# A change to a kernel

A Trainium2 kernel in raw Bass. Each change is traced through the code before it is run; then its result is given, and at the end why.

## The inputs

From the reference program:

~~~python
D_MODEL = 1024
BATCH = 1
SEQ = 1024
DEPTH = 1
EXPAND = 2
D_INNER = EXPAND * D_MODEL
D_CONV = D_INNER // 2
D_RET = D_INNER - D_CONV
RET_HEADS = 4
RET_QK_DIM = 256
RET_V_DIM = D_RET // RET_HEADS
CONV_WIDTH = 31
CHUNK = 128
ROPE_BASE = 10000.0
NORM_EPS = 1e-6
N_IN = 3 * D_CONV + 2 * RET_HEADS * RET_QK_DIM + 2 * D_RET
_first_inputs = first_inputs
_narrow_inputs = first_inputs
CHUNK_2 = 64
D_MIX = D_MODEL
HEAD_DIM = 64
GROUP_W = D_MIX // 4
A_GROUPS = GROUP_W // HEAD_DIM
A_BLOCK = 128
B_HEADS = GROUP_W // HEAD_DIM
B_PREV_CHUNKS = 8
B_BAND = (B_PREV_CHUNKS + 1) * CHUNK_2
REL_CLIP = 128
C_HEADS = GROUP_W // HEAD_DIM
IDX_HEADS = 8
IDX_DIM = 64
TOPK_MAX = 256
Q_BLOCK = 128
T5_BUCKETS = 32
T5_MAX_DIST = 128
N_MEM = 256
M_HEADS = GROUP_W // HEAD_DIM
DEEPNORM_ALPHA = (2 * DEPTH) ** 0.25
DEEPNORM_BETA = (8 * DEPTH) ** -0.25
LN_EPS = 1e-5
D_IN = sum(SPLITS)
_first_inputs_2 = second_inputs
_narrow_inputs_2 = second_inputs
CHUNK_3 = 64
D_FF = 2816
def setup_inputs(seed=0):
    out = dict(first_inputs(seed))
    for name, value in second_inputs(seed + 1).items():
        if name != "x":
            out[name + "_2"] = value
    for name, value in third_inputs(seed + 2).items():
        if name != "x":
            out[name + "_3"] = value
    return out
def setup_inputs(seed=0):
    import zlib
    import numpy as np
    out = dict(_drawn_inputs(seed))
    spreads = {}
    factors = {}
    for name, (base, spread) in spreads.items():
        noise = np.random.default_rng([zlib.crc32(name.encode()), seed]).standard_normal(out[name].shape)
        drawn = base * np.exp(spread * noise) if base else spread * noise
        out[name] = __import__('jax').numpy.asarray(drawn.astype(out[name].dtype))
    for name, factor in factors.items():
        out[name] = (out[name] * factor).astype(out[name].dtype)
    return out
~~~

## The kernel

This version passes the check below. Parts that the changes do not touch are left out, as marked.

~~~python
from contextlib import ExitStack
import numpy as np
import concourse.bass as bass
from concourse import mybir
F32 = mybir.dt.float32
F32R = mybir.dt.float32r
I32 = mybir.dt.int32
ACT = mybir.ActivationFunctionType
ALU = mybir.AluOpType
AXX = mybir.AxisListType.X
P = 128
S = 1024
D = 1024
KT = D // P
TT = S // P
HALF = 512
CONV_W = 31
PAD = CONV_W - 1
HEADS = 4
# ... lines 20 to 42 left out
class Count:
    def __init__(self, eng, sem):
        self.eng, self.sem, self.n = eng, sem, 0
    def then(self, ins):
        self.n += 1
        ins.then_inc(self.sem, 1)
        self.eng.wait_ge(self.sem, self.n)
    def mark(self, ins):
        self.n += 1
        ins.then_inc(self.sem, 1)
    def settle(self):
        self.eng.wait_ge(self.sem, self.n)
def bcast(ap, offset, n, reps=P):
    return bass.AP(ap.tensor, offset, [[0, reps], [1, n]])
def build(nc, a, out):
    top = ExitStack()
    held = []
    def sem(name):
        held.append(nc.alloc_semaphore(name))
        return held[-1]
    def clear_semaphores(keep=()):
        nc.clear_and_free_semaphores([s for s in held if not any(s is k for k in keep)])
        nc.all_engine_barrier()
        held[:] = list(keep)
    def at(kb, name, shape, dt=F32):
        size = 4 * int(np.prod(shape[1:]))
        assert kb * 1024 + size <= 206 * 1024, (name, kb, size)
        return nc.alloc_sbuf_tensor_at(name, shape, dt, offset=17 * 1024 + int(kb * 1024))
    with top:
# ... lines 72 to 77 left out
        ones_col = at(4.1875, "ones_col", [P, 1])
# ... lines 79 to 87 left out
        def first_tiles(sp, src, first, ready):
            for s in range(2):
                sp.dma_start(wt[:, s, :, :], src[first + s, :, :].rearrange("p (k c) -> p k c", k=KT))\
                    .then_inc(ready[s], 16)
# ... lines 92 to 115 left out
        with nc.Block() as block:
            @block.sync
            def _(sp):
# ... lines 119 to 127 left out
            def _(act):
# ... lines 129 to 148 left out
            def _(dve):
                chain = Count(dve, dve1)
# ... lines 151 to 184 left out
            def _(pe):
# ... lines 186 to 206 left out
        clear_semaphores(keep=glu_w)
# ... lines 208 to 236 left out
        def products(bank, w, x, k, n_k, first=True, last=True):
            nc.tensor.matmul(bank, w[0], x[0], start=(first and k == 0), stop=False)
            nc.tensor.matmul(bank, w[0], x[1], start=False, stop=False)
            return nc.tensor.matmul(bank, w[1], x[0], start=False, stop=(last and k == n_k - 1))
        def multiply_split(pe, parts, rhs, n, split, done, free, base, evac_base, pairs=(0, 1)):
# ... lines 242 to 250 left out
        w_parts = (at(185, "w_hi", [P, 2, KT, P], F32R), at(193, "w_lo", [P, 2, KT, P], F32R))
# ... lines 252 to 298 left out
        def first_sync(sp):
            for n in range(2, N_JOBS):
                sp.wait_ge(job_lo, n - 1)
                if is_row(n):
                    m = n - V0
                    src = a["w_v1"][:, m % KT, m // KT * HALF:(m // KT + 1) * HALF]
                else:
                    t, i = tile_of(n)
                    src = t[i, :, :]
# ... lines 308 to 357 left out
        def first_scalar(act):
# ... lines 359 to 373 left out
            for n in range(N_JOBS):
# ... lines 375 to 390 left out
                elif n < G0:
                    m = n - V0
                    if m % KT == KT - 1:
                        for t in range(TT):
                            act.wait_ge(v_mm, m // KT * TT + t + 1)
                            nc.scalar.activation(v[:, t, m // KT * HALF:(m // KT + 1) * HALF],
                                                 pair[t // 2][:, t % 2, :], ACT.Copy).then_inc(evac, 1)
# ... lines 398 to 422 left out
        def first_vector(dve):
# ... lines 424 to 447 left out
            def center():
                dve.wait_ge(mu_mm, 1)
                for k in range(KT):
                    nc.vector.tensor_tensor(cT[:, k, :], cT[:, k, :], flat(pair[2]), ALU.subtract).then_inc(cent_ok, 1)
# ... lines 452 to 465 left out
            def rotate(i):
# ... lines 467 to 477 left out
                nc.vector.tensor_tensor(x1, x1, rot2[:], ALU.subtract).then_inc(rot_step, 1)
                dve.wait_ge(rot_step, i * 6 + 4)
                nc.vector.tensor_tensor(x2, x2, rot1[:], ALU.add).then_inc(rot_step, 1)
            def low_part(n):
                dve.wait_ge(job_hi, n + 1)
                nc.vector.tensor_tensor(slot_view(w_parts[1], n), slot_view(wt, n),
                                        slot_view(w_parts[0], n).bitcast(F32), ALU.subtract).then_inc(job_lo, 1)
# ... lines 485 to 665 left out
        def ret_scalar(act):
# ... lines 667 to 673 left out
            def decays(c):
                act.wait_ge(kt_mm, c + 1)
                for h in range(HEADS):
                    nc.scalar.activation(kd[:, h, :], pair[0][:, h // 2, h % 2 * RET_DK:(h % 2 + 1) * RET_DK],
                                         ACT.Copy, scale=dec[:, HEADS + h:HEADS + h + 1]).then_inc(kd_ok, 1)
            def point_high(j):
# ... lines 680 to 682 left out
                nc.scalar.activation(whole(pw_parts[0], j % 2), whole(wt, j % 2), ACT.Copy).then_inc(pw_hi, 1)
            decays(0)
            act.wait_ge(act_ok, KT)
            for c in range(TT):
# ... lines 687 to 694 left out
                if 1 <= c <= 4:
                    for k in (2 * c - 2, 2 * c - 1):
                        nc.scalar.activation(c_hi[:, k, :], cT[:, k, :], ACT.Copy).then_inc(c_hi_ok, 1)
# ... lines 698 to 703 left out
        def ret_vector(dve):
            chain = Count(dve, ret_dve)
# ... lines 706 to 711 left out
            def point_low(j):
                dve.wait_ge(pw_hi, j + 1)
                nc.vector.tensor_tensor(whole(pw_parts[1], j % 2), whole(wt, j % 2),
                                        whole(pw_parts[0], j % 2).bitcast(F32), ALU.subtract).then_inc(pw_lo, 1)
# ... lines 716 to 718 left out
            for c in range(TT):
# ... lines 720 to 746 left out
                if 1 <= c <= 4:
                    for k in (2 * c - 2, 2 * c - 1):
                        dve.wait_ge(c_hi_ok, k + 1)
                        nc.vector.tensor_tensor(c_lo[:, k, :], cT[:, k, :], c_hi[:, k, :].bitcast(F32),
                                                ALU.subtract).then_inc(c_lo_ok, 1)
# ... lines 752 to 763 left out
        def ret_gpsimd(pool):
            for c in range(TT):
                pool.wait_ge(ot_ok, KT * (c + 1))
                pool.wait_ge(gate_in, 16 * (c + 1))
                y = yrT[:, :, c * P:(c + 1) * P]
# ... lines 769 to 775 stand in the diff
                                                     sem(tag + "_mm"), sem(tag + "_resok"))
            norm_in, norm_sd, h_ok, tr_mm, tr_ok, h_out = (sem(tag + "_var"), sem(tag + "_sd"), sem(tag + "_h"),
                                                           sem(tag + "_tr"), sem(tag + "_trok"), sem(tag + "_hout"))
            own, rms_sq, lo_ok = sem(tag + "_dve"), sem(tag + "_sq"), sem(tag + "_lo")
            part_hi, part_lo = sem(tag + "_part_hi"), sem(tag + "_part_lo")
            parts = isinstance(hT, tuple)
            st = small[:, 0:12]
            mv_, sd, rv, sq_, rr = small[:, 12:14], small[:, 14:15], small[:, 15:16], small[:, 16:17], small[:, 17:18]
# ... lines 784 to 794 stand in the diff
                    sp.wait_ge(h_ok, t + 1)
                    sp.dma_start(dst[t * P:(t + 1) * P, :], xt[:, t % ring, :]).then_inc(h_out, 16)
# ... lines 797 to 802 left out
            def run_tensor(pe, tail=()):
# ... lines 804 to 809 left out
                                                   xt[:, t % ring, k * P:(k + 1) * P], ident[:])
                    last.then_inc(tr_mm, 1)
# ... lines 812 to 827 stand in the diff
                    for t in range(2):
                        for h in range(2):
# ... lines 830 to 835 stand in the diff
                        for n, k in enumerate(w_order):
                            last = product(n, k, t, h)
# ... lines 838 to 851 left out
            def evacuate(act, t):
                act.wait_ge(tr_mm, t + 1)
# ... lines 854 to 870 stand in the diff
                    if first_norm:
                        act.wait_ge(res_ok, t + 1)
# ... lines 873 to 879 left out
                if hT is not None:
                    evacuate(act, TT - 1)
# ... lines 882 to 894 stand in the diff
                    nc.vector.tensor_tensor(hT[1][:, :, t * P:(t + 1) * P],
                                            flat(pair[2]).rearrange("p (k s) -> p k s", s=P),
                                            hT[0][:, :, t * P:(t + 1) * P].bitcast(F32),
                                            ALU.subtract).then_inc(lo_ok, 1)
                for t in range(TT):
# ... lines 900 to 903 left out
                    if first_norm:
                        if t:
                            dve.wait_ge(rms_sq, t)
                        chain.then(nc.vector.tensor_tensor(tmp[:], y_, first_norm[0][:], ALU.mult))
                        nc.vector.tensor_tensor(x_, x_, tmp[:], ALU.add).then_inc(res_ok, 1)
                        dve.wait_ge(norm_sd, 2 * t + 1)
                        chain.then(nc.vector.reciprocal(rr, sd))
                        chain.then(nc.vector.scalar_tensor_tensor(x_, x_, rr, first_norm[1][:], ALU.mult, ALU.mult))
                    else:
                        nc.vector.scalar_tensor_tensor(x_, x_, alpha, y_, ALU.mult, ALU.add).then_inc(res_ok, 1)
                        dve.wait_ge(res_ok, t + 1)
                        if bias:
                            chain.then(nc.vector.tensor_tensor(x_, x_, bias[0][:], ALU.add))
                    for h in range(2):
                        chain.mark(nc.vector.bn_stats(st[:, 6 * h:6 * h + 6], x_[:, h * HALF:(h + 1) * HALF]))
                    chain.settle()
                    nc.vector.bn_aggr(mv_, st).then_inc(norm_in, 1)
                    dve.wait_ge(norm_in, t + 1)
                    chain.then(nc.vector.scalar_tensor_tensor(x_, x_, mv_[:, 0:1], g_bc[:], ALU.subtract, ALU.mult))
                    dve.wait_ge(norm_sd, n_norms * (t + 1))
                    chain.then(nc.vector.reciprocal(rv, sd))
                    nc.vector.scalar_tensor_tensor(x_, x_, rv, b_bc[:], ALU.mult, ALU.add).then_inc(h_ok, 1)
                    if t and parts:
                        low_part(t - 1)
# ... lines 928 to 933 stand in the diff
        lg_bc = at(161, "lg_bc", [P, D])
        lb_bc = at(165, "lb_bc", [P, D])
        xo = [at(kb, f"xo{i}", [P, D]) for i, kb in enumerate((169, 173, 177))]
# ... lines 937 to 948 left out
        set_ok, vec_in, x_hi_ok, wo_hi_ok, x_lo_ok, wo_lo_ok, wo_used = (sem("o1_" + x) for x in (
# ... lines 950 to 961 left out
        def x_parts(k):
            return yc_parts if k < KT else yr_parts
        at_low = [0]
        def out_lows(dve, upto):
            for n in range(at_low[0], min(upto, N_STEPS)):
                k = K_ORDER[n % NK]
                dve.wait_ge(wo_hi_ok, n + 1)
                nc.vector.tensor_tensor(wo_parts[1][:, n % 2, :], wo_raw[:, n % 2, :],
                                        wo_parts[0][:, n % 2, :].bitcast(F32), ALU.subtract).then_inc(wo_lo_ok, 1)
                if n < NK:
                    x = x_parts(k)
                    dve.wait_ge(x_hi_ok, n + 1)
                    nc.vector.tensor_tensor(x[1][:, k % KT, :], (ycT if k < KT else yrT)[:, k % KT, :],
                                            x[0][:, k % KT, :].bitcast(F32), ALU.subtract).then_inc(x_lo_ok, 1)
            at_low[0] = max(at_low[0], min(upto, N_STEPS))
        def out_sync(sp):
# ... lines 978 to 983 left out
            def store(t):
                sp.wait_ge(h_ok, t + 1)
                sp.dma_start(h2[t * P:(t + 1) * P, :], xo[t % 3][:]).then_inc(h2_out[t % 3], 16)
# ... lines 987 to 992 left out
            for to, src in ((lg_bc, a["ln_in_g"]), (lb_bc, a["ln_in_b"]), (fg_bc, a["final_g"])):
                sp.dma_start(to[:], bcast(src, 0, D)).then_inc(vec_in, 16)
# ... lines 995 to 1012 left out
            sp.dma_start(b_row[:], bcast(a["b_row2"], 0, N_R2)).then_inc(b_in, 16)
# ... lines 1014 to 1065 left out
        def out_scalar(act):
            at_high = [0]
            def highs(upto):
                for n in range(at_high[0], min(upto, N_STEPS)):
# ... lines 1070 to 1077 left out
                    nc.scalar.activation(wo_parts[0][:, n % 2, :], wo_raw[:, n % 2, :], ACT.Copy).then_inc(wo_hi_ok, 1)
                    if n < NK:
                        nc.scalar.activation(x_parts(k)[0][:, k % KT, :], (ycT if k < KT else yrT)[:, k % KT, :],
                                             ACT.Copy).then_inc(x_hi_ok, 1)
                at_high[0] = max(at_high[0], min(upto, N_STEPS))
            def evacuate(t):
                act.wait_ge(tr_mm, t + 1)
                nc.scalar.activation(h2_parts[0][:, :, t * P:(t + 1) * P], flat(pair[1]).rearrange("p (k s) -> p k s", s=P),
                                     ACT.Copy).then_inc(tr_ok, 1)
# ... lines 1087 to 1114 left out
        def out_vector(dve):
# ... lines 1116 to 1123 left out
            def normalize(j, t):
# ... lines 1125 to 1127 left out
                for h in range(2):
                    nc.vector.bn_stats(st1[:, j, 6 * h:6 * h + 6], xo[j][:, h * HALF:(h + 1) * HALF]).then_inc(bn_ok, 1)
# ... lines 1130 to 1139 left out
            def low_part(t):
                dve.wait_ge(tr_ok, t + 1)
                nc.vector.tensor_tensor(h2_parts[1][:, :, t * P:(t + 1) * P],
                                        flat(pair[1]).rearrange("p (k s) -> p k s", s=P),
                                        h2_parts[0][:, :, t * P:(t + 1) * P].bitcast(F32),
                                        ALU.subtract).then_inc(h2_lo_ok, 1)
# ... lines 1146 to 1148 left out
            for g, tokens in enumerate(O_GROUPS):
# ... lines 1150 to 1163 left out
                if g == 0:
                    dve.wait_ge(vec_in, 48)
# ... lines 1166 to 1232 left out
        mixedT = at(52, "mixedT", [P, KT, S])
# ... lines 1234 to 1237 left out
        a_in, a_gelu, a_sd, a_mv, a_v_ok, a_mm, a_own, ws_ok, a_mul, a_mixed = (sem(x) for x in (
# ... lines 1239 to 1249 left out
        def channel_high(act, n):
# ... lines 1251 to 1253 left out
            nc.scalar.activation(ch_hi_of(n)[:], ch_raw[n % 3], ACT.Copy).then_inc(ch_hi, 1)
# ... lines 1255 to 1268 left out
        def mix_sync(sp):
# ... lines 1270 to 1281 left out
            sp.dma_start(a_g_bc[:], bcast(a["a_ln_g"], 0, MEM)).then_inc(a_in, 16)
            sp.dma_start(a_b_bc[:], bcast(a["a_ln_b"], 0, MEM)).then_inc(a_in, 16)
# ... lines 1284 to 1287 left out
        def mix_gpsimd(pool):
            for n in range(N_CH):
                pool.wait_ge(ch_hi, n + 1)
                nc.gpsimd.tensor_tensor(ch_part_lo[n % 3][:], ch_raw[n % 3], ch_hi_of(n)[:].bitcast(F32),
                                        ALU.subtract).then_inc(ch_lo, 1)
            pool.wait_ge(ch_mm, N_CH)
            for c in range(2):
# ... lines 1295 to 1300 stand in the diff
            return (NR0, N_R2) if n else (0, NR0)
        def mix_tensor(pe):
            def row_projection(step, n):
                c0, c1 = row_columns(n)
                pe.wait_ge(row_lo, step + 1)
                for t in range(TT):
# ... lines 1307 to 1309 left out
                    bank = row_bank(j)[:, 0:c1 - c0]
                    for k in range(KT):
                        last = products(bank, [x[:, k, t * P:(t + 1) * P] for x in h2_parts],
# ... lines 1313 to 1386 left out
        def mix_scalar(act):
            def row_high(step, n):
                act.wait_ge(wr_in, 16 * (step + 1))
                nc.scalar.activation(w_row[n][0][:], w_row[n][1][:], ACT.Copy).then_inc(row_hi, 1)
# ... lines 1391 to 1421 left out
            for m in range(2):
                act.wait_ge(memT_mm, m + 1)
                nc.scalar.activation(memT[:, :, m * P:(m + 1) * P],
                                     flat(pair[1 + m]).rearrange("p (k s) -> p k s", s=P), ACT.Copy).then_inc(memT_ok, 1)
            for i in range(4):
                act.wait_ge(kv_mm, i + 1)
                nc.scalar.activation((kmT if i < 2 else vm)[:, i % 2, :], pair[1 + i // 2][:, i % 2, 0:MEM],
                                     ACT.Copy).then_inc(kv_ok, 1)
# ... lines 1430 to 1442 left out
        def mix_vector(dve):
            chain = Count(dve, a_own)
            ROWS_AT = [2, 4, 5, 6, 7, 9, 10, 11]
            def row_low(step, n):
                dve.wait_ge(row_hi, step + 1)
                nc.vector.tensor_tensor(w_row[n][2][:], w_row[n][1][:], w_row[n][0][:].bitcast(F32),
                                        ALU.subtract).then_inc(row_lo, 1)
# ... lines 1450 to 1525 left out
            nc.vector.tensor_scalar(thr, found, TOPK - 0.5, 1.0, ALU.is_ge, ALU.subtract).then_inc(thr_ok, 1)
# ... lines 1527 to 1556 left out
        def tie_operation(dve, n):
# ... lines 1558 to 1563 left out
            elif i == 1:
                nc.vector.tensor_tensor_scan(out=x, data0=ones_col[:].broadcast_to([P, (t + 1) * P]), data1=x, initial=0.0,
                                             op0=ALU.mult, op1=ALU.add).then_inc(tie_step, 1)
            elif i == 2:
                nc.vector.tensor_scalar(x, x, room, None, ALU.is_le).then_inc(tie_step, 1)
            elif i == 3:
                nc.vector.scalar_tensor_tensor(x, sc, least, x, ALU.is_ge, ALU.mult).then_inc(tie_step, 1)
            elif i == 4:
                nc.vector.scalar_tensor_tensor(sc, sc, least, x, ALU.is_gt, ALU.max).then_inc(tie_step, 1)
            else:
                nc.vector.tensor_scalar(sc, sc, 1.0, -NEG, ALU.subtract, ALU.mult).then_inc(tie_step, 1)
# ... lines 1575 to 1580 stand in the diff
        gated_rep = at(179, "gated_rep", [P, 2, P])
        def chan_keys(name):
# ... lines 1583 to 1614 left out
        at_bias = [sem(f"at_bias{i}") for i in range(2)]
        at_c, atsc_mm, drained, maxed, sc_max, ex_ok = (sem("at_" + x) for x in (
# ... lines 1617 to 1623 stand in the diff
            return pair[3][:, m % 2, P:2 * P]
        def score_banks(n):
            if width(n) > HALF:
# ... lines 1627 to 1631 left out
        def score_view(n, hh):
            b = score_banks(n)
            return flat(pair[hh])[:, b[0] * HALF:b[0] * HALF + width(n)]
        def attend_sync(sp):
            sp.wait_ge(ch_mm, N_CH)
            sp.dma_start(bias_b[1][:], a["bias_b"][:, 2:4, :]).then_inc(at_bias[1], 16)
            sp.dma_start(bias_b[0][:], a["bias_b"][:, 0:2, :]).then_inc(at_bias[0], 16)
# ... lines 1639 to 1646 stand in the diff
                first, _ = g["span"](t)
                before = free_when(n)
# ... lines 1649 to 1653 left out
                for c0 in range(0, width(n), HALF):
                    w = min(HALF, width(n) - c0)
                    for hh in range(2):
                        r = 64 * hh
                        last = nc.tensor.matmul(pair[hh][:, score_banks(n)[c0 // HALF], 0:w],
                                                chT[g["q"] + p][r:r + 64, t * P:(t + 1) * P],
                                                g["keys"](2 * p + hh)[:, first * P + c0:first * P + c0 + w],
# ... lines 1661 to 1663 left out
            def transposes(n):
                for u in units_of[n]:
                    _, hh, k0, count = units[u]
# ... lines 1667 to 1674 left out
            def values(n):
                g, t, p = at_items[n]
                first, tiles = g["span"](t)
# ... lines 1678 to 1698 left out
        def attend_scalar(act):
# ... lines 1700 to 1708 left out
            def copies(n, hh):
                for u in units_of[n]:
                    _, h_, k0, count = units[u]
# ... lines 1712 to 1716 left out
                    nc.scalar.activation(at_items[n][0]["pt"][:, n % 2 * 2 + hh, k0 * P:(k0 + count) * P],
                                         t_bank[u % 2][:, 0:count * P], ACT.Copy).then_inc(pt_ok, 1)
# ... lines 1719 to 1724 left out
        def attend_vector(dve):
# ... lines 1726 to 1751 left out
            def reciprocals(n):
# ... lines 1753 to 1758 left out
                nc.vector.tensor_copy(sums_rep[:, n % 2, :, :], rsum[:, at0:at0 + 2].rearrange(
                    "p (h o) -> p h o", o=1).broadcast_to([P, 2, 64])).then_inc(rs_ok, 1)
# ... lines 1761 to 1790 left out
        with nc.Block() as block:
            @block.sync
            def _(sp):
# ... lines 1794 to 1799 left out
            def _(pe):
# ... lines 1801 to 1806 left out
            def _(act):
# ... lines 1808 to 1813 left out
            def _(dve):
# ... lines 1815 to 1818 left out
                attend_vector(dve)
            @block.gpsimd
# ... lines 1821 to 1827 stand in the diff
        N_WIN = sum(4 + w.bit_length() - 1 for w in POOL_WINDOWS)
        def w3_tile(n):
            return a["w_ch3"][P3_ORDER[n], :, :]
        def first_of_third(sp):
            for n in range(2):
# ... lines 1833 to 1847 stand in the diff
        pool_inv = at(15, "pool_inv", [P, 4, 16])
        pool_w = at(13, "pool_w", [P, 4, P])
        lbs = at(4.25, "lbs", [P, 8, 4])
        p3_raw = [wt[:, 0, :, :], wt[:, 1, :, :], at(116, "p3_raw", [P, KT, P])[:]]
        p3_lo = [at(kb, f"p3_lo{i}", [P, KT, P], F32R)[:] for i, kb in enumerate((5, 9, 116))]
        p3_hi_at = [at(kb, f"p3_hi{i}", [P, KT, P], F32R)[:] for i, kb in enumerate((120, 124, 48, 148))]
        second_mm, second_stored = second_out[4:]
# ... lines 1855 to 1860 left out
        N_DEC, N_QE = 4, 3
        dec_e = at(152, "dec_e", [P, N_DEC, S])
# ... lines 1863 to 1874 stand in the diff
        items = [(h, kind) for h in range(HEADS) for kind in kinds]
        N_ITEM3, FIRST_WINDOW = len(items), 7
        def upto(n, which):
            return sum(which(kind) for _, kind in items[:max(0, n + 1)])
# ... lines 1879 to 1886 left out
        def items_in(w):
            first = PER_TILE * (w - FIRST_WINDOW) + LOOK
            return [n for n in range(first, first + PER_TILE) if 0 <= n < N_ITEM3]
# ... lines 1890 to 1897 left out
        def half_slot3(x, n):
            flat_x = x.rearrange("p k c -> p (k c)")
            return flat_x if n < N_T3 else flat_x[:, 0:HALF]
# ... lines 1901 to 1904 left out
        diff_ok, abs_ok, exp_ok, qe_ok, ke_ok, lv_mm, merged, rows_ok = (sem(x) for x in (
            "diff_ok", "abs_ok", "exp_ok", "qe_ok", "ke_ok", "lv_mm", "merged", "rows_ok"))
# ... lines 1907 to 1913 stand in the diff
        with nc.Block() as block:
            @block.sync
            def _(sp):
                second_out[0](sp)
                sp.wait_ge(second_mm, TT)
                for n in range(2, N_J3):
                    if n >= 3:
                        sp.wait_ge(tile3_mm, n - 2)
                    src = w3_tile(n).rearrange("p (k c) -> p k c", k=KT) if n < N_T3 else a["w_i3"][:, n - N_T3, :]
                    sp.dma_start(p3_raw[n % 3] if n < N_T3 else raw_slot(n), src).then_inc(p3_w[n % 3], 16)
                sp.wait_ge(i_mm, TT)
                for k in (0, 2):
                    sp.dma_start(w_o3[:, k:k + 2, :], a["w_out3"][:, k:k + 2, :]).then_inc(wo3_early, 16)
            @block.gpsimd
            def _(pool):
                def low(n):
                    pool.wait_ge(w3_hi, n + 1)
                    nc.gpsimd.tensor_tensor(half_slot3(p3_lo[n % 3], n), raw_slot(n),
                                            half_slot3(p3_hi(n), n).bitcast(F32), ALU.subtract).then_inc(w3_lo, 1)
# ... lines 1933 to 1941 left out
                low(0)
                low(1)
# ... lines 1944 to 1947 left out
                for w in range(N_T3):
                    if w:
                        low(w + 1)
                    for n in items_in(w):
# ... lines 1952 to 1957 stand in the diff
                    h, kind = items[n]
                    if not has_mm(kind):
                        return
                    bank = pair[2 + n % 2]
# ... lines 1962 to 2032 left out
                def pooled(g):
                    if g:
                        pe.wait_ge(pool_ok, g)
# ... lines 2036 to 2065 left out
            def _(act):
                def high(n):
# ... lines 2068 to 2072 left out
                    nc.scalar.activation(half_slot3(p3_hi(n), n), raw_slot(n), ACT.Copy).then_inc(w3_hi, 1)
# ... lines 2074 to 2088 left out
                def rows(n):
# ... lines 2090 to 2092 left out
                    nc.scalar.activation(decay(n), flat(pair[2 + n % 2]), ACT.Copy).then_inc(rows_ok, 1)
# ... lines 2094 to 2099 left out
                for w in range(N_T3):
# ... lines 2101 to 2113 left out
                    nc.scalar.activation(p3[:, P3_ORDER[w], :], flat(p3_pair(w)),
                                         (ACT.Copy, ACT.Silu, ACT.Sigmoid, ACT.Silu)[P3_ORDER[w] // 4]).then_inc(p3_out, 1)
# ... lines 2116 to 2118 left out
                for i, t in enumerate(I_ORDER):
                    if t % 2 == 0:
                        act.wait_ge(i_mm, i + 1)
                        nc.scalar.activation(vi[:, t, :], pair[t // 2][:, t % 2, :], ACT.Copy).then_inc(i_out, 1)
                for c in range(TT):
# ... lines 2124 to 2132 left out
                    if c < 4:
                        act.wait_ge(pool_mm, c + 1)
                        nc.scalar.activation(y3T[:, c, :], flat(pair[3]), ACT.Copy,
                                             scale=col("pool_scale", c)).then_inc(pool_ok, 1)
            @block.vector
            def _(dve):
                second_out[3](dve)
                own = Count(dve, lb_dve)
# ... lines 2141 to 2188 left out
                def difference(n):
# ... lines 2190 to 2198 left out
                    nc.vector.tensor_tensor(e, b, b[:, :, m - 1:m].broadcast_to([P, S // size, size]),
                                            ALU.subtract).then_inc(diff_ok, 1)
                def queries_decayed(n):
# ... lines 2202 to 2204 left out
                    q, e, to = queries(n), dec_e[:, n % N_DEC, :], queries(n)
                    if is_level(kind):
                        q, e = halves(q, kind)[:, :, 1, :], halves(e, kind)[:, :, 1, :]
                        to = qe[:, n % N_QE, :].rearrange("p (c m) -> p c m", m=1 << kind)
# ... lines 2209 to 2211 left out
                    nc.vector.tensor_tensor(to, q, e, ALU.mult).then_inc(qe_ok, 1)
                def merge(n):
# ... lines 2214 to 2226 left out
                    to = score[:, h, :].rearrange("p (c b t m) -> p c b t m", c=TT, t=2, m=m)[:, :, :, 1, :]
# ... lines 2228 to 2250 left out
                chain = Count(dve, own3)
# ... lines 2252 to 2260 left out
                for c in range(TT):
                    if c < TT - 1:
                        dve.wait_ge(st3_mm, c + 1)
                        dve.wait_ge(o3_mm, c + 1)
                        for h in range(HEADS):
                            nc.vector.scalar_tensor_tensor(state3[:, h, :], state3[:, h, :], elast[:, h, c:c + 1],
# ... lines 2267 to 2269 left out
                    chain.then(nc.vector.reciprocal(rs3, sd3))
                    if c:
                        dve.wait_ge(ot3_mm, c)
                    for h in range(HEADS):
                        last = nc.vector.tensor_scalar(on3[:, h, :], pair[0][:, c % 2, h * P:(h + 1) * P],
# ... lines 2275 to 2277 left out
                        gate(c - 1)
                gate(TT - 1)
# ... lines 2280 to 2292 stand in the diff
        up_first = [[at(kb, f"up_{name}{i}", [P, KT, P], F32R)[:] for kb, name in pl]
                    for i, pl in enumerate((((156, "hi"), (80, "lo")), ((201, "hi"), (9, "lo"))))]
# ... lines 2295 to 2299 left out
        with nc.Block() as block:
            @block.sync
            def _(sp):
                third_out[0](sp)
                for n in (2, 3):
                    sp.wait_ge(*((up_split, 3) if n == 2 else (up_mm, 4)))
                    sp.dma_start(wt[:, n % 2, :, :], a["w_up"][n, :, :].rearrange("p (k c) -> p k c", k=KT))\
                        .then_inc(up_w[n % 2], 16)
                load_tiles(sp, a["w_up"], 4, 2 * FT - 4, up_w, up_split, 4)
# ... lines 2309 to 2313 left out
            def _(pool):
                pool.sem_inc(up_split, 2)
                for n in range(4):
                    w_hi, w_lo = up_first[n] if n < 2 else [x[:, n % 2, :, :] for x in up_parts]
                    pool.wait_ge(up_w[n % 2], 16 * (n // 2 + 1))
                    if n >= 2:
                        pool.wait_ge(third_mm, TT)
                    nc.gpsimd.tensor_tensor(w_hi, wt[:, n % 2, :, :], ones_col[:].rearrange(
                        "p (a b) -> p a b", b=1).broadcast_to([P, KT, P]), ALU.mult).then_inc(up_hi, 1)
                    pool.wait_ge(up_hi, n + 1)
                    nc.gpsimd.tensor_tensor(w_lo, wt[:, n % 2, :, :], w_hi.bitcast(F32), ALU.subtract).then_inc(up_split, 1)
                split_tiles(pool, up_parts, 2 * FT - 4, up_w, up_hi, up_split, up_mm, 4)
            @block.tensor
            def _(pe):
# ... lines 2328 to 2349 left out
            def _(act):
# ... lines 2351 to 2365 left out
            def _(dve):
# ... lines 2367 to 2400 left out
        with nc.Block() as block:
            @block.sync
            def _(sp):
# ... lines 2404 to 2421 left out
            def _(act):
                act.dma_start(lg_d[:], bcast(a["ln2_g"], 0, D)).then_inc(dn_vec, 16)
                act.dma_start(lb_d[:], bcast(a["ln2_b"], 0, D)).then_inc(dn_vec, 16)
                def high_parts(g, i):
                    for s in range(2):
                        act.wait_ge(dn_w[s], i * 16 + (g * FT // 2 + 1) * 16)
                        act.wait_ge(dn_used, i * 2 + (g * FT + s + 1))
                        nc.scalar.activation(dn_parts[0][:, s, :, :], wt[:, s, :, :], ACT.Copy).then_inc(dn_hi_ok, 1)
                        nc.scalar.activation(g_parts[0][:, s, :], gT[:, bass.ds(i * 2 + s, 1), g * HALF:(g + 1) * HALF]
                                             .rearrange("p o s -> p (o s)"), ACT.Copy).then_inc(dn_hi_ok, 1)
# ... lines 2432 to 2443 left out
            def _(pool):
                for g in range(2):
                    with pool.Fori(0, FT // 2) as i:
                        for s in range(2):
                            pool.wait_ge(dn_hi_ok, i * 4 + (g * 2 * FT + 2 * s + 2))
                            nc.gpsimd.tensor_tensor(dn_parts[1][:, s, :, :], wt[:, s, :, :],
                                                    dn_parts[0][:, s, :, :].bitcast(F32),
                                                    ALU.subtract).then_inc(dn_lo_ok, 1)
                            nc.gpsimd.tensor_tensor(g_parts[1][:, s, :],
# ... lines 2453 to 2455 left out
                                                    ALU.subtract).then_inc(dn_lo_ok, 1)
            @block.tensor
            def _(pe):
                pe.sem_inc(dn_used, 2)
                def steps(g, i, first, last_):
                    for s in range(2):
                        pe.wait_ge(dn_lo_ok, i * 4 + (g * 2 * FT + 2 * s + 2))
                        for t in range(NG):
                            if g and first and s == 0:
                                pe.wait_ge(dn_res, t + 1)
                            for h in range(2):
                                tok = slice(t * P, (t + 1) * P)
                                bank = pair[t][:, h, :]
# ... lines 2469 to 2487 left out
            def _(dve):
                chain = Count(dve, dn_own)
# ... lines 2490 to 2592 left out
        "w_up": tiled(x["w_up_3"][0])[up], "w_down": rows(x["w_down_3"][0]),
# ... lines 2594 to 2608 left out
~~~

## The check

Each version is built for the chip and then run in the instruction-level simulator with its race detector on. The run must end, and the outputs must be finite and agree with the reference within bounds. A version can fail by a data race, a semaphore race, a deadlock, NaN or inf, wrong values, a read of memory that it has not written, or a refusal by the build. The simulator fills memory that was never written with NaN and refuses most reads of bytes that still belong to an earlier tile.

## Change 1, to the kernel above

~~~diff
--- before.py
+++ after.py
@@ -769,7 +769,7 @@
                 nc.gpsimd.tensor_tensor(y, y, gate_c[:], ALU.mult).then_inc(gated, 1)
         def project_out(tag, lhs, w_tile, w_order, w_loads, res_src, xt, tmp, small, g_bc, b_bc, g_src, b_src, dst,
                         hT=None, alpha=None, bias=None, first_norm=None,
-                        prefetch=None, early=None, split=None):
+                        prefetch=None, split=None):
             ring = xt.shape[1]
             out_w, vec_in, res_in, out_mm, res_ok = ([sem(f"{tag}_w{i}") for i in range(len(w_loads))], sem(tag + "_vec"),
                                                      [sem(f"{tag}_res{i}") for i in range(ring)],
@@ -784,11 +784,19 @@
             vecs = [(g_bc, g_src), (b_bc, b_src)] + ([bias] if bias else []) + ([first_norm[1:]] if first_norm else [])
             n_norms = 2 if first_norm else 1
             nk = len(w_order)
+            late = [("x", 1)] + [(side, n) for n in range(2, nk) for side in "wx"] + [("x", 0)]
+            def late_parts(n):
+                return late.index(("x", n)) + 1
+            def part(j):
+                side, n = late[j]
+                k = w_order[n]
+                source = w_tile(k) if side == "w" else split["raw"][:, k, :]
+                return [split[side][i](k) for i in range(2)] + [source]
             def run_sync(sp):
+                for i, (to, src, _) in enumerate(w_loads):
+                    sp.dma_start(to, src).then_inc(out_w[i], 16)
                 for t in range(ring):
                     sp.dma_start(xt[:, t, :], res_src[t * P:(t + 1) * P, :]).then_inc(res_in[t], 16)
-                for i, (to, src, _) in enumerate(w_loads):
-                    sp.dma_start(to, src).then_inc(out_w[i], 16)
                 if prefetch:
                     prefetch(sp)
                 for t in range(TT):
@@ -812,16 +820,15 @@
                 def product(n, k, t, h):
                     bank = pair[t % 2][:, h, :]
                     if split:
-                        return products(bank, [x[:, k, t * P:(t + 1) * P] for x in split["x"]],
-                                        [w[:, k, h * HALF:(h + 1) * HALF] for w in split["w"]], n, nk)
+                        x = split["first"] if n == 0 and t < 2 else [x(k) for x in split["x"]]
+                        return products(bank, [v[:, t * P:(t + 1) * P] for v in x],
+                                        [w(k)[:, h * HALF:(h + 1) * HALF] for w in split["w"]], n, nk)
                     return nc.tensor.matmul(bank, lhs(k, t), w_tile(k)[:, h * HALF:(h + 1) * HALF],
                                             start=(n == 0), stop=(n == nk - 1))
-                if early and not split:
-                    pe.wait_ge(*early)
                 for n, k in enumerate(w_order):
-                    if split:
-                        pe.wait_ge(part_lo, 2 * n + 2)
-                    else:
+                    if split and n:
+                        pe.wait_ge(part_lo, late_parts(n))
+                    elif not split:
                         for i in range(len(w_loads)):
                             if n == w_loads[i][2]:
                                 pe.wait_ge(out_w[i], 16)
@@ -830,6 +837,8 @@
                             last = product(n, k, t, h)
                         if n == nk - 1:
                             last.then_inc(out_mm, 1)
+                if split:
+                    pe.wait_ge(part_lo, len(late))
                 for t in range(2, TT):
                     pe.wait_ge(res_ok, t - 1)
                     for h in range(2):
@@ -854,17 +863,19 @@
                 nc.scalar.activation((hT[0] if parts else hT)[:, :, t * P:(t + 1) * P],
                                      flat(pair[2]).rearrange("p (k s) -> p k s", s=P), ACT.Copy).then_inc(tr_ok, 1)
             def run_scalar(act, ahead=None):
-                for i, (to, src) in enumerate(vecs):
-                    act.dma_start(to[:], bcast(src, 0, D)).then_inc(vec_in, 16)
                 if split:
-                    act.wait_ge(*early)
-                    for n, k in enumerate(w_order):
+                    for j in range(len(late)):
                         for i in range(len(w_loads)):
-                            if n == w_loads[i][2]:
+                            if late[j] == ("w", w_loads[i][2]):
                                 act.wait_ge(out_w[i], 16)
-                        nc.scalar.activation(split["w"][0][:, k, :], w_tile(k), ACT.Copy).then_inc(part_hi, 1)
-                        nc.scalar.activation(split["x"][0][:, k, :], split["raw"][:, k, :], ACT.Copy)\
-                            .then_inc(part_hi, 1)
+                        high, _, source = part(j)
+                        nc.scalar.activation(high, source, ACT.Copy).then_inc(part_hi, 1)
+                        if j == 2:
+                            for to, src in vecs:
+                                act.dma_start(to[:], bcast(src, 0, D)).then_inc(vec_in, 16)
+                else:
+                    for to, src in vecs:
+                        act.dma_start(to[:], bcast(src, 0, D)).then_inc(vec_in, 16)
                 if ahead:
                     ahead(act)
                 for t in range(TT):
@@ -882,13 +893,10 @@
             def run_vector(dve):
                 chain = Count(dve, own)
                 if split:
-                    for n, k in enumerate(w_order):
-                        dve.wait_ge(part_hi, 2 * n + 1)
-                        nc.vector.tensor_tensor(split["w"][1][:, k, :], w_tile(k),
-                                                split["w"][0][:, k, :].bitcast(F32), ALU.subtract).then_inc(part_lo, 1)
-                        dve.wait_ge(part_hi, 2 * n + 2)
-                        nc.vector.tensor_tensor(split["x"][1][:, k, :], split["raw"][:, k, :],
-                                                split["x"][0][:, k, :].bitcast(F32), ALU.subtract).then_inc(part_lo, 1)
+                    for j in range(len(late)):
+                        high, low, source = part(j)
+                        dve.wait_ge(part_hi, j + 1)
+                        nc.vector.tensor_tensor(low, source, high.bitcast(F32), ALU.subtract).then_inc(part_lo, 1)
                 dve.wait_ge(vec_in, 16 * len(vecs))
                 def low_part(t):
                     dve.wait_ge(tr_ok, t + 1)
@@ -928,6 +936,14 @@
                 if parts:
                     low_part(TT - 1)
             return run_sync, run_tensor, run_scalar, run_vector, out_mm, h_out
+        def first_parts(pool, early, own, raw_w, w_parts, raw_x, x_parts):
+            chain = Count(pool, own)
+            ones = ones_col[:].broadcast_to([P, D])
+            for i, (raw, (high, low)) in enumerate(zip(raw_w + [raw_x], w_parts + [x_parts])):
+                if i == 0:
+                    pool.wait_ge(*early)
+                chain.then(nc.gpsimd.tensor_tensor(high, raw, ones[:, 0:raw.shape[1]], ALU.mult))
+                nc.gpsimd.tensor_tensor(low, raw, high.bitcast(F32), ALU.subtract)
         h2_parts = (at(52, "h2_hi", [P, KT, S], F32R), at(20, "h2_lo", [P, KT, S], F32R))
         h2 = nc.dram_tensor("h2", (S, D), F32, kind="Internal").ap()
         fg_bc = at(157, "fg_bc", [P, D])
@@ -1295,6 +1311,9 @@
                 pool.wait_ge(a_mul, c + 1)
                 nc.gpsimd.tensor_tensor(mixedT[:, c, :], chT[chan("a_u", c)][:], chT[chan("a_g", c)][:],
                                         ALU.mult).then_inc(a_mixed, 1)
+            pool.wait_ge(a_mixed, 2)
+            first_parts(pool, (wo2_early, 64), wo2_own, [w_o2_tile(k) for k in range(2)],
+                        [(w_o2_hi[k][:], w_o2_lo[:, k, :]) for k in range(2)], mixedT[:, 0, 0:2 * P], x2_first)
         def row_bank(j):
             return pair[3 * (j % 4 // 2)][:, j % 2, :]
         def row_columns(n):
@@ -1575,6 +1594,12 @@
         bias_b = [at(201, "bias_b0", [P, 2, BAND]), at(46, "bias_b1", [P, 2, BAND])]
         t5 = at(84, "t5", [P, HEADS, S])
         w_o2 = at(116, "w_o2", [P, KT, D])
+        w_o2_ahead = [at(kb, f"w_o2_{k}", [P, D]) for k, kb in ((6, 180), (7, 201))]
+        w_o2_hi = [at(kb, f"w_o2_hi{k}", [P, D], F32R) for k, kb in enumerate((36, 40, 24, 28, 32, 16, 20, 44))]
+        w_o2_lo = at(116, "w_o2_lo", [P, KT, D], F32R)
+        x2_first = [at(13 + i, f"x2_first{i}", [P, 2 * P], F32R)[:] for i in range(2)]
+        def w_o2_tile(k):
+            return w_o2_ahead[k - 6][:] if k >= 6 else w_o2[:, k, :]
         small_x = at(177, "small_x", [P, 32])
         nmax, sums, mx, rsum = small_x[:, 0:4], small_x[:, 4:12], small_x[:, 12:16], small_x[:, 16:24]
         sums_rep = at(178, "sums_rep", [P, 2, 2, 64])
@@ -1617,7 +1642,7 @@
             "t5", "sc", "drained", "maxed", "max", "exp"))
         attr_mm, pt_ok, pv_mm, inv_sums, rs_ok, rep_ok, mixed_ok, corner_ok = (sem("at_" + x) for x in (
             "tr", "pt", "pv", "inv", "rs", "rep", "mixed", "corner"))
-        wo2_early = sem("wo2_early")
+        wo2_early, wo2_own = sem("wo2_early"), sem("wo2_own")
         def o_slot(m):
             return pair[3][:, m % 2, 0:P]
         def rep_slot(m):
@@ -1639,8 +1664,8 @@
             sp.wait_ge(a_mixed, 2)
             sp.dma_start(t5[:], a["bias_c"]).then_inc(at_c, 16)
             sp.wait_ge(mixed_ok, FIRST_C)
-            for k in range(2):
-                sp.dma_start(w_o2[:, k, :], a["w_out2"][:, k, :]).then_inc(wo2_early, 16)
+            for k in (0, 1, 6, 7):
+                sp.dma_start(w_o2_tile(k), a["w_out2"][:, k, :]).then_inc(wo2_early, 16)
         def attend_tensor(pe):
             def scores(n):
                 g, t, p = at_items[n]
@@ -1821,7 +1846,7 @@
             def _(pool):
                 ret_gpsimd(pool)
                 mix_gpsimd(pool)
-        clear_semaphores(keep=(wo2_early,))
+        clear_semaphores()
         h3T = (at(84, "h3_hi", [P, KT, S], F32R), at(174, "h3_lo", [P, KT, S], F32R))
         p3_w = [sem(f"p3_w{s}") for s in range(3)]
         P3_ORDER = [0, 1, 2, 3, 4, 8, 5, 9, 6, 10, 7, 11, 12, 13, 14, 15]
@@ -1833,15 +1858,17 @@
                 sp.dma_start(wt[:, n, :, :], w3_tile(n).rearrange("p (k c) -> p k c", k=KT)).then_inc(p3_w[n], 16)
         h3 = nc.dram_tensor("h3", (S, D), F32, kind="Internal").ap()
         ALPHA = float(2.0 ** 0.25)
-        second_out = project_out("out2", lambda k, t: mixedT[:, k, t * P:(t + 1) * P], lambda k: w_o2[:, k, :],
+        mixed_lo = at(52, "mixed_lo", [P, KT, S], F32R)
+        second_out = project_out("out2", lambda k, t: mixedT[:, k, t * P:(t + 1) * P], w_o2_tile,
                     [0, 1, 6, 7, 2, 3, 4, 5],
-                    [(w_o2[:, k:k + 2, :], a["w_out2"][:, k:k + 2, :], n) for n, k in ((2, 6), (4, 2), (6, 4))], h2,
+                    [(w_o2[:, k:k + 2, :], a["w_out2"][:, k:k + 2, :], n) for n, k in ((4, 2), (6, 4))], h2,
                     at(152, "xt2", [P, 2, D]), None, at(160, "small4", [P, 32]), at(161, "lg2", [P, D]),
                     at(165, "lb2", [P, D]), a["ln_g2"], a["ln_b2"], h3, hT=h3T, alpha=ALPHA,
                     bias=(at(169, "bo2", [P, D]), a["b_out2"]),
-                    prefetch=first_of_third, early=(wo2_early, 32),
-                    split={"raw": mixedT, "x": (h3T[0], at(52, "mixed_lo", [P, KT, S], F32R)),
-                           "w": (at(16, "w_o2_hi", [P, KT, D], F32R), at(116, "w_o2_lo", [P, KT, D], F32R))})
+                    prefetch=first_of_third,
+                    split={"raw": mixedT, "first": x2_first,
+                           "x": (lambda k: h3T[0][:, k, :], lambda k: mixed_lo[:, k, :]),
+                           "w": (lambda k: w_o2_hi[k][:], lambda k: w_o2_lo[:, k, :])})
         p3 = at(16, "p3", [P, 2 * KT, S])
         masks = at(80, "masks", [P, LEVELS + 1, P], I32)
         win = [at(136 + 4.125 * i, f"win{i}", [P, S + 16]) for i in range(2)]
@@ -1863,12 +1890,14 @@
         qe = at(168, "qe", [P, N_QE, HALF])
         vi = at(152, "vi", [P, TT, HALF])
         y3T = at(84, "y3T", [P, KT, S])
-        state3 = at(168, "state3", [P, HEADS, P])
-        on3 = at(170, "on3", [P, HEADS, P])
-        sq3 = at(172, "sq3", [P, HEADS, P])
+        state3 = at(201, "state3", [P, HEADS, P])
+        on3 = at(203, "on3", [P, HEADS, P])
+        sq3 = at(80, "sq3", [P, HEADS, P])
         elast = at(15.75, "elast", [P, HEADS, TT])
         small5 = at(15.875, "small5", [P, 16])
         w_o3 = at(116, "w_o3", [P, KT, D])
+        w_o3_hi, w_o3_lo = at(169, "w_o3_hi", [P, KT, D], F32R), at(116, "w_o3_lo", [P, KT, D], F32R)
+        x3_first = [at(13 + i, f"x3_first{i}", [P, 2 * P], F32R)[:] for i in range(2)]
         QT, FT3, GT = 4, 8, 12
         N_T3, N_J3, LOOK, PER_TILE = 2 * KT, 3 * KT, 2, 5
         kinds = ["diag"] + list(range(LEVELS)) + ["end", "start"]
@@ -1907,7 +1936,7 @@
         el_ok, o3_mm, st3_mm, st3_ok, sq3_ok, sd3_ok, on3_ok, ot3_mm, y3_ok, own3 = (sem(x) for x in (
             "el_ok", "o3_mm", "st3_mm", "st3_ok", "sq3_ok", "sd3_ok", "on3_ok", "ot3_mm", "y3_ok", "own3"))
         pool_mm, pool_ok = sem("pool_mm"), sem("pool_ok")
-        wo3_early = sem("wo3_early")
+        wo3_early, wo3_own = sem("wo3_early"), sem("wo3_own")
         ms3, sd3, rs3 = small5[:, 0:4], small5[:, 4:8], small5[:, 8:12]
         N_SCORES, N_LV = upto(N_ITEM3, is_score), upto(N_ITEM3, has_mm)
         I_ORDER = [4, 5, 6, 7, 2, 3, 0, 1]
@@ -1952,6 +1981,8 @@
                         keys_decayed(n)
                 for n in range(N_T3 + 1, N_J3):
                     low(n)
+                first_parts(pool, (wo3_early, 32), wo3_own, [w_o3[:, k, :] for k in range(2)],
+                            [(w_o3_hi[:, k, :], w_o3_lo[:, k, :]) for k in range(2)], y3T[:, 0, 0:2 * P], x3_first)
             @block.tensor
             def _(pe):
                 def level(n):
@@ -2280,13 +2311,15 @@
         h4T = (at(16, "h4_hi", [P, KT, S], F32R), at(48, "h4_lo", [P, KT, S], F32R))
         h4 = nc.dram_tensor("h4", (S, D), F32, kind="Internal").ap()
         up_w = [sem(f"up_w{s}") for s in range(2)]
+        y3_lo = at(84, "y3_lo", [P, KT, S], F32R)
         third_out = project_out("out3", lambda k, t: y3T[:, k, t * P:(t + 1) * P], lambda k: w_o3[:, k, :],
                     list(range(KT)), [(w_o3[:, k:k + 2, :], a["w_out3"][:, k:k + 2, :], k) for k in (4, 6)], h3,
                     at(148, "xt3", [P, 2, D]), None, at(160, "small6", [P, 32]), at(161, "lg3", [P, D]),
                     at(165, "lb3", [P, D]), a["ln1_g"], a["ln1_b"], h4, hT=h4T, alpha=ALPHA,
-                    prefetch=lambda sp: first_tiles(sp, a["w_up"], 0, up_w), early=(wo3_early, 32),
-                    split={"raw": y3T, "x": (h4T[0], at(84, "y3_lo", [P, KT, S], F32R)),
-                           "w": (at(169, "w_o3_hi", [P, KT, D], F32R), at(116, "w_o3_lo", [P, KT, D], F32R))})
+                    prefetch=lambda sp: first_tiles(sp, a["w_up"], 0, up_w),
+                    split={"raw": y3T, "first": x3_first,
+                           "x": (lambda k: h4T[0][:, k, :], lambda k: y3_lo[:, k, :]),
+                           "w": (lambda k: w_o3_hi[:, k, :], lambda k: w_o3_lo[:, k, :])})
         gT = at(80, "gT", [P, FT, S])
         ua = at(168, "ua", [P, 4, S])
         up_parts = (at(184, "up_hi", [P, 2, KT, P], F32R), at(192, "up_lo", [P, 2, KT, P], F32R))
~~~

### Trace

1. The diff, in order.
 - `project_out` loses `early`. `late`, `late_parts` and `part` are new, and `run_sync` issues weight loads before residual loads.
 - `product` uses `split["first"]` for n = 0, t < 2. PE waits on `part_lo` by `late` position, and for all of it before t = 2.
 - `run_scalar` and `run_vector` walk `late`; the vector DMAs go out after j = 2.
 - New `first_parts` on GpSimd splits two weight tiles and 256 columns of x.
 - `mix_gpsimd` calls it, with tiles at 36 and 40 (high), 116 and 120 (low), 13 and 14 (x).
 - `w_o2_ahead` is at 180 and 201; four early DMAs raise `wo2_early` to 64; that semaphore is no longer kept.
 - The out2 call takes per-tile callables.
 - `state3`, `on3`, `sq3` move to 201, 203, 80. `w_o3_hi`/`w_o3_lo` are declared earlier, and `x3_first` sits at 13 and 14.
 - The third block's GpSimd program ends with `first_parts`; the out3 call follows the out2 form.

2. `late` with nk = 8: entry 0 is ("x",1), entries 1 to 12 are w2, x2, ..., w7, x7, and entry 13 is ("x",0), 14 in all. PE at n = 0 waits for nothing here; at n = 1 `late_parts(1)` = 1; at n = 2 it is 3; at n = 7 it is 13. Weights 0 and 1 have no entry, so `first_parts` must have made them in the previous block. Before t = 2 the wait is 14, which covers x0, read from the full tile only for t >= 2. ACT increments `part_hi` once per entry, DVE waits j + 1 and increments `part_lo` once. The counts agree.

3. Do the weights arrive before they are split? For out2, `w_loads` now starts at n = 4 and n = 6, that is k = 2,3 and 4,5 of the order `[0, 1, 6, 7, 2, 3, 4, 5]`. Positions 2 and 3 are k = 6, 7, loaded by `for k in (0, 1, 6, 7)`. The 4 DMAs give 64, which `(wo2_early, 64)` takes whole. For out3, `for k in (0, 2)` loads tiles 0 to 3, two DMAs, 32, and `w_loads` brings 4 to 7. `late[j] == ("w", w_loads[i][2])` hits once for each. Complete.

4. Is the split legal in place? `w_o2_lo` at 116 lies on `w_o2` element for element. ACT's high part reads the raw tile, then DVE after `part_hi` reads the raw and writes the low over it. For k = 6, 7 the source is at 180 or 201 and the target at 140 or 144. `h3_lo` at 174 spans 180 and 201, but DVE writes it in `low_part`, behind its own `late` loop and a wait on `tr_ok`. Its reads there are preceded by ACT's, proved by `part_hi`. `evacuate` writes `h3_hi` only after `tr_mm`, which needs DVE's normalised tile, behind all 14 low parts.

5. `first_parts` operands: GpSimd `tensor_tensor`, all in SBUF, with `ones_col` broadcast; no PSUM operand. `chain.then` waits for each high before the low that reads it. The low instructions raise no semaphore. Their readers are in the next block; what the end of a Block waits for is not printed, though `clear_semaphores` contains an all-engine barrier. The low of one tile and the high of the next touch different bytes. This stays open but weak.

6. Mix call: `raw_x` is `mixedT[:, 0, 0:2 * P]`. It is written by `nc.gpsimd.tensor_tensor(mixedT[:, c, :], ...).then_inc(a_mixed, 1)`, and the added `pool.wait_ge(a_mixed, 2)` proves both writes complete. The explicit wait is the right closing. The w tiles are covered by `wo2_early`. What still reads 36 to 44 then is in lines left out; `bias_b1` at 46 runs to 50.5 if `BAND` is 576, and stays clear. Tile 7 at 201 replaces `bias_b0`, behind `sp.wait_ge(mixed_ok, FIRST_C)`.

7. Third-block call: which wait covers `raw_x`, here `y3T[:, 0, 0:2 * P]`? The writer is ACT, in its chunk loop: `act.wait_ge(pool_mm, c + 1)`, then `nc.scalar.activation(y3T[:, c, :], flat(pair[3]), ACT.Copy, ...).then_inc(pool_ok, 1)`. At c = 0 that writes all 1024 columns of `y3T[:, 0, :]` and raises `pool_ok` to 1. `first_parts` waits on `(wo3_early, 32)` at i = 0 and afterwards only on its own `wo3_own`. Unlike the mix call, no wait stands in front of it; the lines just before are `low(n)` for n = 17 to 23, which wait on `w3_hi`.

8. Could `wo3_early` imply `pool_ok` >= 1 indirectly? SP raises it after `sp.wait_ge(i_mm, TT)`, so it shows that PE finished the eight i products. ACT enters its chunk loop only after the `i` loop; the last even t is 0, at position 6 of `I_ORDER`, so that loop waits for `i_mm` 7. For the implication PE would have to wait, between its seventh and eighth i product, on something ordered after ACT's copy, such as `pool_ok`. `pooled(g)` waits on it only for g >= 1, and its place among the left-out PE lines is not printed. `w3_hi` 24 cannot help either: those highs feed the i products, and ACT itself waits for an i product before its chunk loop. On the printed lines nothing orders ACT's write of `y3T[:, 0, :]` against GpSimd's two reads.

9. A second exposure at the same call: `x3_first` occupies 13 to 15, and `pool_w = at(13, "pool_w", [P, 4, P])` is 2 KiB, the same 13 to 15. By its name and the four-window shape, `pool_w` holds the matrices for the pooled products; the reading lines are left out. The four pooled results go to `pair[3]`, one at a time, each after the first behind `pool_ok`, so products 1 to 3 run after ACT has entered its chunk loop. GpSimd writes both halves of 13 to 15 with no wait on `pool_mm` or `pool_ok`. That overwrite would be unordered too.

10. Does elapsed time help? The DMA and four Pool operations on 1024 columns come first, so ACT's copy may well have landed, giving right values. The absence of an ordering edge remains whatever the timing. If the read came early, the bytes at 84 hold old `h3_hi`, finite instead of NaN.

11. The other moves: `state3` and `on3` at 201 to 205 replace part of `h3_lo`; `w_o3_hi` tiles 0 and 1 at 169 to 177 cover `qe` and `h3_lo`. The `i_mm` wait covers the i products' reads of `h3_lo`; the level products' place is left out. `sq3` at 80 lies on `masks`, whose reads are not all printed.

12. Weighing: the split order, counts and in-place parts hold. The unguarded read of `y3T[:, 0, 0:256]` in the third block, followed by the write over `pool_w`, lacks an edge on every schedule. The race detector is expected to report it before any value is compared. A data race is forecast; wrong values would be the lesser alternative.

Verdict before the run: it fails with a data race (chance of passing: 7 in 100).

### Result

The version failed with a data race.

~~~text
RaceCondition: Single-core race (core 0)
READ(y3T_13985) without proper synchronization with prior op WRITE(y3T_13985) which is Activation instruction #872, but this READ is only synchronized with Activation instructions through #862.
Prior Instruction I-16615 : ACT Activation wait:S[pool_mm]>=1 out=[dt.float32@y3T_13985_set:[[8192, 128], [1, 1024]]] in=[dt.float32@pair3_set:[[1024, 128], [1, 1024]], 0, dt.float32@cols_49_set+329:[[518, 128], [1, 1]], 0] func=ActivationFunctionType.Copy  update:S[pool_ok]++1
Current Instruction I-14213 :  PL TensorTensor out=[dt.float32r@x3_first0_13994_set:[[256, 128], [1, 256]]] in=[dt.float32@y3T_13985_set:[[8192, 128], [1, 256]], dt.float32@ones_col_55_set:[[1, 128], [0, 256]]] op=AluOpType.mult  update:S[wo3_own]++1
~~~

## Trying a fix

Steps 7 and 8 found it: the READ of `y3T` into `x3_first0` is the Pool call's first multiply, and the WRITE, Activation #872 behind `pool_mm` >= 1, is ACT's copy at c = 0, beyond the synchronized #862. Step 9's overwrite of `pool_w` needs `pool_ok` 4.

~~~diff
--- before.py
+++ after.py
@@ -1982,4 +1982,5 @@
                 for n in range(N_T3 + 1, N_J3):
                     low(n)
+                pool.wait_ge(pool_ok, 4)
                 first_parts(pool, (wo3_early, 32), wo3_own, [w_o3[:, k, :] for k in range(2)],
                             [(w_o3_hi[:, k, :], w_o3_lo[:, k, :]) for k in range(2)], y3T[:, 0, 0:2 * P], x3_first)
~~~

ACT raises `pool_ok` once for each c < 4, each after its `pool_mm` wait. Count 4 therefore orders the `y3T` copy and all four pooled products before the Pool writes at 13 and 14. The call ends the Pool program, so a cycle is unlikely. The main risk is a hidden fault at the moved tiles or in the out3 block, whose neighbouring lines are partly left out; passing remains likelier than not. Chance of passing: 82 in 100.

The patched version passed the check.

The run confirms that the wait orders the `y3T` read; the patched version was not run on a chip. "the Pool call's first multiply" is false: `raw_x` comes at i = 2, the third. Placed before the call, the wait also holds back the two weight splits, more order than they need, and gives up their overlap with the pooled copies. For the reported read alone, count 1 is enough; that the `pool_w` overwrite needs count 4 rests on left-out lines.

## Why change 1 failed

The deciding rule is that a read on one engine of what another wrote must be ordered after that write by semaphores, directly or through other engines. The Trainium skill's architecture page gives it: engines run in parallel and synchronise only through semaphores. A chip could split stale bytes; that was not run. Before the change the following block made these parts: ACT the high part, and DVE the low part after waiting on `part_hi`.

The trace in hindsight. The forecast was right. Steps 7 and 8 decided it and hold. Step 6's "runs to 50.5" rests on `BAND` being 576, which the kernel's printed lines do not show. Step 8 left the place of `pooled(g)` open; the result settles that no edge came from there. Step 9's second exposure rests on unprinted reads, and the message does not report it; in the patched version the wait for `pool_ok` 4 precedes those writes. The doubts of steps 5 and 11 are settled only as far as the patched version, which keeps those lines, passed the simulator.

To carry over. When a change moves work to another engine or into an earlier block, find the writer of each operand and check that the new reader is ordered after that write, most plainly by a wait on the writer's own semaphore; a wait covering the weights does not by itself cover the activations.
